# A change to a kernel

A Trainium2 kernel in Tile. Each change is traced through the code before it is run; then its result is given, and at the end why.

## The inputs

From the reference program:

~~~python
D_MODEL = 1024
BATCH = 1
SEQ = 1024
DEPTH = 2
N_META = 16
N_A_LAYERS = DEPTH // 2
N_B_LAYERS = DEPTH - N_A_LAYERS
NORM_EPS = 1e-6
GDN_QK_HEADS = 8
GDN_V_HEADS = 16
GDN_DK = 128
GDN_DV = 128
GDN_CONV = 4
GDN_CHUNK = 64
GDN_QK_W = GDN_QK_HEADS * GDN_DK
GDN_V_W = GDN_V_HEADS * GDN_DV
GDN_CONV_W = 2 * GDN_QK_W + GDN_V_W
GDN_IN_W = GDN_CONV_W + GDN_V_W + 2 * GDN_V_HEADS
MLA_HEADS = 16
MLA_NOPE = 128
MLA_ROPE = 64
MLA_V = 128
MLA_Q_RANK = 256
MLA_KV_RANK = 128
MLA_QK = MLA_NOPE + MLA_ROPE
MLA_V_W = MLA_HEADS * MLA_V
MLA_IN_W = MLA_Q_RANK + MLA_V_W
ROPE_THETA = 10000.0
Q_BLOCK = 128
kernel_name = "yoco_gdn_mla_hybrid"
_drawn_inputs = setup_inputs
def setup_inputs(seed: int = 0) -> dict:
    key = jax.random.key(seed)
    ks = jax.random.split(key, 20)
    nrm = lambda k, shape, s: jax.random.normal(k, shape, jnp.float32) * s
    gain = lambda k, shape: 1.0 + 0.02 * jax.random.normal(k, shape, jnp.float32)
    dt = jnp.exp(jax.random.uniform(ks[5], (N_A_LAYERS, GDN_V_HEADS), jnp.float32,
                                    math.log(1e-3), math.log(1e-1)))
    return {
        "x": nrm(ks[0], (BATCH, SEQ, D_MODEL), 1.0),
        "meta_tokens": nrm(ks[1], (N_META, D_MODEL), 1.0),
        "pre_norm": gain(ks[2], (DEPTH, D_MODEL)),
        "post_norm": gain(ks[3], (DEPTH, D_MODEL)),
        "gdn_w_in": nrm(ks[4], (N_A_LAYERS, D_MODEL, GDN_IN_W), D_MODEL ** -0.5),
        "gdn_conv_w": nrm(ks[6], (N_A_LAYERS, GDN_CONV, GDN_CONV_W), GDN_CONV ** -0.5),
        "gdn_a_log": jnp.log(jax.random.uniform(ks[7], (N_A_LAYERS, GDN_V_HEADS), jnp.float32, 1.0, 16.0)),
        "gdn_dt_bias": dt + jnp.log(-jnp.expm1(-dt)),
        "gdn_out_norm": gain(ks[8], (N_A_LAYERS, GDN_DV)),
        "gdn_w_out": nrm(ks[9], (N_A_LAYERS, GDN_V_W, D_MODEL), GDN_V_W ** -0.5),
        "kv_norm": gain(ks[10], (D_MODEL,)),
        "kv_w_down": nrm(ks[11], (D_MODEL, MLA_KV_RANK + MLA_ROPE), D_MODEL ** -0.5),
        "kv_latent_norm": gain(ks[12], (MLA_KV_RANK,)),
        "kv_w_up": nrm(ks[13], (MLA_KV_RANK, MLA_HEADS * (MLA_NOPE + MLA_V)), MLA_KV_RANK ** -0.5),
        "mla_w_in": nrm(ks[14], (N_B_LAYERS, D_MODEL, MLA_IN_W), D_MODEL ** -0.5),
        "mla_q_latent_norm": gain(ks[15], (N_B_LAYERS, MLA_Q_RANK)),
        "mla_w_q_up": nrm(ks[16], (N_B_LAYERS, MLA_Q_RANK, MLA_HEADS * MLA_QK), MLA_Q_RANK ** -0.5),
        "mla_w_out": nrm(ks[17], (N_B_LAYERS, MLA_V_W, D_MODEL), MLA_V_W ** -0.5),
    }
def setup_inputs(seed=0):
    import zlib
    import numpy as np
    out = dict(_drawn_inputs(seed))
    spreads = {}
    factors = {'post_norm': 2.744,
     'gdn_out_norm': 2.943,
     'kv_norm': 4.772,
     'kv_latent_norm': 4.028,
     'mla_q_latent_norm': 8.0}
    for name, (base, spread) in spreads.items():
        noise = np.random.default_rng([zlib.crc32(name.encode()), seed]).standard_normal(out[name].shape)
        drawn = base * np.exp(spread * noise) if base else spread * noise
        out[name] = __import__('jax').numpy.asarray(drawn.astype(out[name].dtype))
    for name, factor in factors.items():
        out[name] = (out[name] * factor).astype(out[name].dtype)
    return out
~~~

## The kernel

This version passes the check below. Parts that the changes do not touch are left out, as marked.

~~~python
import math
import numpy as np
import concourse.bass as bass
import concourse.tile as tile
from concourse import mybir
F32 = mybir.dt.float32
F32R = mybir.dt.float32r
I32 = mybir.dt.int32
AF = mybir.ActivationFunctionType
ALU = mybir.AluOpType
AX = mybir.AxisListType
PSUM = bass.MemoryType.PSUM
DRAM = bass.MemoryType.DRAM
P = 128
L = 1040
NM = 16
D = 1024
KT = 8
EPS = 1e-6
# ... lines 20 to 26 stand in the diff
    ident = (r == c)
    ut = (r <= c)
    mneg = np.where(r <= c, 0.0, -1e30)
    bd32 = (r // 32 == c // 32)
    cmask = np.where(r >= c, 0.0, -1e30)
    cm = np.concatenate([ident, ut, mneg, bd32, cmask], 1).astype(np.float32)
    inv = (np.float32(10000.0) ** (-np.arange(0, 64, 2, dtype=np.float32) / np.float32(64))).astype(np.float32)
    ang = (np.arange(L, dtype=np.float32)[:, None] * inv[None, :]).astype(np.float32)
    cs = np.concatenate([np.cos(ang), np.sin(ang)], 1).astype(np.float32)
    rope = np.zeros((128, 9, 64), np.float32)
    rope[:16, 0] = cs[:16]
    rope[:, 1:] = cs[16:].reshape(8, 128, 64).transpose(1, 0, 2)
    return {"c_masks": cm, "c_rope": rope.reshape(128, 576)}
def build(nc, tc, A, out, dbg=None):
    dbg = dbg or {}
    act, dve, pool, pe, sp = nc.scalar, nc.vector, nc.gpsimd, nc.tensor, nc.sync
    def f(ap):
        return ap.bitcast(F32)
    def split_load(hi, lo, raw, src):
        sp.dma_start(raw, src)
        split(hi, lo, raw)
    def split(hi, lo, src):
        act.copy(hi, src)
        dve.tensor_tensor(lo, src, f(hi), op=ALU.subtract)
    def mm(out_, l, r, start, stop):
        pe.matmul(out_, l, r, start=start, stop=stop)
    def mm3(out_, pairs):
        n = len(pairs)
        for i, ((lh, ll), (rh, rl)) in enumerate(pairs):
            mm(out_, lh, rh, i == 0, False)
            mm(out_, lh, rl, False, False)
            mm(out_, ll, rh, False, i == n - 1)
    def mm_tok(pt, gh, gl, n, wh, wl, k):
        if n >= 32:
            mm(pt[:n], gh[:, :n], wh, k == 0, False)
            mm(pt[:n], gh[:, :n], wl, False, False)
            mm(pt[:n], gl[:, :n], wh, False, k == 15)
        else:
            mm(pt[:2 * n], gh[:, :2 * n], wh, k == 0, False)
            mm(pt[:n], gh[:, :n], wl, False, k == 15)
    def fold(pl, pt):
        sm = pl.tile([P, 512], F32, name="ojunk", bufs=1)
        act.copy(sm[:32], pt[:32])
# ... lines 70 to 109 left out
        dve.tensor_scalar(onh, vp[:, ON:ON + 1], 0.5, None, op0=ALU.mult)
    def newton_rsqrt(e, y, v, t):
        e.tensor_scalar(y.bitcast(I32), v.bitcast(I32), -0.5, float(0x5F3759DF), op0=ALU.mult, op1=ALU.add)
        for _ in range(3):
            e.tensor_tensor(t, v, y, op=ALU.mult)
            e.tensor_tensor(t, t, y, op=ALU.mult)
            e.tensor_scalar(t, t, -0.5, 1.5, op0=ALU.mult, op1=ALU.add)
            e.tensor_tensor(y, y, t, op=ALU.mult)
    def rstd(pl, dst, ss, width, e=None):
        e = e or pool
        n = ss.shape[0]
        v = pl.tile([P, 1], F32, name="rv", bufs=2)[:n]
        t = pl.tile([P, 1], F32, name="rt_", bufs=2)[:n]
        e.tensor_scalar(v, ss, 1.0 / width, EPS, op0=ALU.mult, op1=ALU.add)
        e.tensor_scalar(dst.bitcast(I32), v.bitcast(I32), -0.5, -554047172.0, op0=ALU.mult, op1=ALU.add)
        c = -2.0 ** (-13.0 / 27.0)
        for _ in range(3):
            e.tensor_scalar(t, v, dst, dst, op0=ALU.mult, op1=ALU.mult)
            e.tensor_scalar(dst, t, -3.0 * c * c, dst, op0=ALU.add, op1=ALU.mult)
            c = -2.0 * c ** 3
    h_es = contextlib.ExitStack()
    hp = h_es.enter_context(tp_(name="hp", bufs=1))
    w1a, w1pts, w1pair = [], [], [None, None]
    G1TAGS = ((("zs", L, 2), ("vT", L, 1), ("gcb", 800, 1)), (("zs", L, 2), ("tu", 1056, 1), ("bm", 1056, 1)))
    def w1_tile(k):
        if k % 2 == 0:
            w1pair[:] = [hp.tile([P, L], F32R, name=f"{nm}{k // 2}", tag=f"{nm}{k // 2}") for nm in ("hsh", "hsl")]
        return [x[:, (k % 2) * 512:(k % 2) * 512 + 512] for x in w1pair]
    p_es = contextlib.ExitStack()
    with contextlib.ExitStack() as g_es:
        wp = g_es.enter_context(tp_(name="wp", bufs=2))
        ps = p_es.enter_context(tp_(name="ps", bufs=1, space=PSUM))
        hsh, hsl = [[hp.tile([P, L], F32R, name=f"{nm}{k}", tag=f"{nm}{k}") for k in range(KT)] for nm in ("hsh", "hsl")]
        gp = g_es.enter_context(tp_(name="gp", bufs=1))
        def proj_part(pt, hi, lo, k, n0, n):
            xh, xl = hsh[k][:, n0:n0 + n], hsl[k][:, n0:n0 + n]
            mm(pt[:, :n], hi, xh, k == 0, False)
            mm(pt[:, :n], hi, xl, False, False)
            mm(pt[:, :n], lo, xh, False, k == KT - 1)
# ... lines 149 to 155 stand in the diff
                    t0, tn = TOK[c]
                    tag = next(xtags)
                    if tag == "MT":
                        xw = gp.tile([P, 8, 2, 128], F32, name="xt", tag=tag, bufs=2).rearrange("p a b c -> p (a b c)")
                        xt = xw[:, :D]
                    elif tag == "mt":
                        xt = xw[:, D:]
                    elif tag:
                        xt = gp.tile([P, L], F32, name="xt", tag=tag, bufs=2)[:, :D]
                    else:
                        xt = xpool.tile([P, D], F32, name="xt", bufs=5)
                    sp.dma_start(xt[:tn], A["meta_tokens"] if c == 0 else A["x"][t0 - 16:t0 - 16 + tn])
                    if c == 0:
                        junk = gp.tile([P, L], F32, name="junk", tag="vT", bufs=1)[:, :D]
                    ss, rs = stats[:, c:c + 1], stats[:, 16 + c:17 + c]
                    act.activation(junk[:tn], xt[:tn], AF.Square, accum_out=ss[:tn])
                    rstd(gp, rs[:tn], ss[:tn], D, dve if c in (1, 3, 6, 8) else pool)
                    dve.tensor_scalar(xt[:tn], xt[:tn], rs[:tn], None, op0=ALU.mult)
                    xts.append(xt)
            w_in = A["gdn_w_in"][0].rearrange("(k p) c -> p k c", p=P)
# ... lines 176 to 182 stand in the diff
                pool.tensor_tensor(hl[1], raw, f(hl[0]), op=ALU.subtract)
                first_w.append(hl)
            first_pts = [ps.tile([P, 512], F32, name="pt", tag="proj", bufs=3) for _ in NCH]
            for pi, (n0, n, cs) in enumerate(NCH):
                for d in range(KT):
                    pt = ps.tile([P, 512], F32, name="pt", **dict(zip(("tag", "bufs"), next(xbanks))))
                    for c in cs:
                        t0, tn = TOK[c]
                        xt = xts[c]
                        pe.transpose(pt[:, t0 - n0:t0 - n0 + tn], xt[:tn, d * 128:(d + 1) * 128], ident[:tn, :tn])
                    act.activation(hsh[d][:, n0:n0 + n], pt[:, :n], AF.Copy, scale=vecs[:, PN0 + d:PN0 + d + 1])
                    dve.scalar_tensor_tensor(hsl[d][:, n0:n0 + n], pt[:, :n], vecs[:, PN0 + d:PN0 + d + 1],
                                             f(hsh[d][:, n0:n0 + n]), op0=ALU.mult, op1=ALU.subtract)
                for k in range(KT):
                    hi, lo = first_w[k // 2]
                    proj_part(first_pts[pi], hi[:, k % 2], lo[:, k % 2], k, n0, n)
        hq = g_es.enter_context(tp_(name="hq", bufs=1))
        ngct = gp.tile([P, 9, 16], F32, name="ngct")
        egc = gp.tile([P, 9, 16], F32, name="egc")
        egl = gp.tile([P, 9, 16], F32, name="egl")
# ... lines 203 to 209 stand in the diff
        sp.dma_start(rowp[:, 0], A["gdn_dt_bias"][0].partition_broadcast(P))
        sp.dma_start(rowp[:, 1], A["gdn_a_log"][0].partition_broadcast(P))
        ea = gp.tile([P, 16], F32, name="ea")
        act.activation(ea, rowp[:, 1], AF.Exp)
        ba = gp.tile([P, 1056], F32, name="ba", tag="bm", bufs=1)[:64, :L]
        for (n0, n, _) in NCH:
            pt = ps.tile([P, 512], F32, name="pt", tag="tr", bufs=1)
            for k in range(KT):
                parts = [(pt[:64, :n], wb2[:, k], hsh[k][:, n0:n0 + n]), (pt[:32, :n], wb2[:, k, 0:32], hsl[k][:, n0:n0 + n])]
                for i, (o, wx, x) in enumerate(parts if k < KT - 1 else parts[::-1]):
                    mm(o, wx, x, k == i == 0, k == KT - 1 and i == 1)
            act.copy(ba[:, n0:n0 + n], pt[:64, :n])
        bs = gp.tile([P, 8, 2, 128], F32, name="bs", tag="MT", bufs=2).rearrange("p a b c -> p (a b c)")
        gcr = gp.tile([P, 1056], F32, name="gcr", tag="tu", bufs=1)[:16, :L]
        small_at = iter(range(0, 2048, 144))
        t = lambda nm: bs[:, (i_ := next(small_at)):i_ + 144].rearrange("p (c x) -> p c x", c=9)
        gt = t("gt")
        def decay_steps():
            tb = ps.tile([P, 8, 64], F32, name="tb", tag="tr", bufs=1)
            tb0 = ps.tile([P, 512], F32, name="tb0", tag="tp", bufs=4)
            for c, (t0, tn) in enumerate(TOK):
                pe.transpose(tb[:, c - 1] if c else tb0[:16, 0:64], ba[:, t0:t0 + tn], ident[:64, :64])
            bt = bs[:, 1760:2048].rearrange("p (c x) -> p c x", c=9)
            pool.memset(bt, 0.0)
            act.copy(bt[:16, 0], tb0[:16, 32:64])
            act.copy(bt[:, 1:], tb[:, :, 32:64])
            dve.tensor_tensor(bt[:16, 0], bt[:16, 0], tb0[:16, 0:32], op=ALU.add)
            dve.tensor_tensor(bt[:, 1:], bt[:, 1:], tb[:, :, 0:32], op=ALU.add)
            bb, aa = bt[:, :, 0:16], bt[:, :, 16:32]
            ya, spa, na, e, u, l, d, w = [t(x) for x in ("ya", "spa", "na", "e", "u", "l", "d", "w")]
            act.activation(beta, bb, AF.Tanh, scale=0.5)
            dve.tensor_scalar(beta, beta, 0.5, 0.5, op0=ALU.mult, op1=ALU.add)
            dve.tensor_tensor(ya, aa, rowp[:, 0:1].broadcast_to([P, 9, 16]), op=ALU.add)
            dve.scalar_tensor_tensor(na, ya, -1.0, ya, op0=ALU.mult, op1=ALU.min)
            act.activation(e, na, AF.Exp)
            dve.tensor_scalar(u, e, 1.0, None, op0=ALU.add)
            act.activation(l, u, AF.Ln)
            dve.tensor_scalar(d, u, -1.0, None, op0=ALU.add)
            dve.tensor_scalar(w, d, 0.0, None, op0=ALU.is_equal)
# ... lines 249 to 268 left out
            for (n0, n, cs) in NCH:
# ... lines 270 to 273 left out
                act.copy(gcr[:, n0:n0 + n], pr[:16, :n])
# ... lines 275 to 278 left out
        KQ_LATE = 4
        K0, K02 = 4, 2
        OUTL, SCL = 14, 9
        OUT7, SC7 = 14, 9
        MRATE, BRATE, NFILL, N0, STAGES, N7 = 1.0, 1.2, 77, 86, 5, 64
        ZP, XP = (), ()
        MPRIO, TPRIO, RPRIO, WPRIO = 0, 0, 0, 0
        D1, D2 = 3, 6
        def shifted(gen, by):
            while True:
                tc.cur_priority += by
                n = next(gen, gen)
                tc.cur_priority -= by
                if n is gen:
                    return
                yield
        def later(n, fn, soon=True):
            late.append([n, fn, soon])
        def tick(flush=False):
            for e in list(late):
                e[0] -= 1
            while True:
                due = [e for e in late if e[0] <= 0 or flush and e[2]]
                if not due:
                    break
                e = min(due, key=lambda e: e[0])
                late.remove(e)
                e[1]()
        decays = decay_steps()
        later(D1, lambda: next(decays))
        later(D2, lambda: next(decays, None))
        vcol = lambda i: 2 * QKW + i * 128
        zcol = lambda i: 4096 + i * 128
        order = [0, vcol(0), vcol(1), QKW + 128]
        for g in range(7):
            order += [(g + 1) * 128, zcol(2 * g), zcol(2 * g + 1), vcol(2 * g + 2), vcol(2 * g + 3)]
            if g < 6:
                order += [QKW + (g + 2) * 128]
        order += [zcol(14), zcol(15)]
# ... lines 318 to 332 stand in the diff
                wready.append((nx, hi, lo))
            nx, hi, lo = wready.pop(0)
            assert nx == (col, kq)
            return hi, lo
        def proj_gen(col, evac):
            pts = [ps.tile([P, 512], F32, name="pt", tag="proj", bufs=3) for _ in NCH]
            for kq in range(4):
                hi, lo = next_weights(col, kq)
                for (n0, n, _), pt in zip(NCH, pts):
                    if n0:
                        yield
                    for j in range(2):
                        proj_part(pt, hi[:, j], lo[:, j], 2 * kq + j, n0, n)
                yield
            for i, (n0, n, _) in enumerate(NCH):
                evac(pts, i, n0, n)
# ... lines 349 to 355 stand in the diff
                    pn = NCH[i - 1][1]
                    act.copy(xp[:, 0:3], pts[i - 1][:, pn - 3:pn])
                act.copy(xp[:, 3:3 + n], pts[i][:, :n])
                o = new(i)
                dst.append(o)
                act.activation(o, pts[i][:, :n], AF.Copy, scale=wc(3))
                for j in (2, 1, 0):
                    dve.scalar_tensor_tensor(o, xp[:, j:j + n], wc(j), o, op0=ALU.mult, op1=ALU.add)
                t = gp.tile([P, 400], F32, name="tanh", bufs=3)
                act.activation(t[:, :n], o, AF.Tanh)
                dve.scalar_tensor_tensor(o, t[:, :n], 1.0, o, op0=ALU.add, op1=ALU.mult)
            return ev
        def conv_gen(col, ct, dst, new):
            yield from proj_gen(col, conv_ev(ct, dst, new))
        def chunk(src, c):
            i = [c in cs for _, _, cs in NCH].index(True)
            t0, n = TOK[c]
            return src[i][:, t0 - NCH[i][0]:t0 - NCH[i][0] + n]
        def tok_stats(src, ss, tok, cc):
            tp = ps.tile([P, 512], F32, name="tp", tag="tr", bufs=1)
            for i, c in enumerate(cc):
                t0, tn = TOK[c]
                pe.transpose(tp[:tn, i * 128:(i + 1) * 128], chunk(src, c), ident)
            n = TOK[cc[0]][1]
            if tok is not None:
                kt = hq.tile([P, len(cc), 128], F32, name=f"ktok{cc[0]}", bufs=2)
                act.copy(kt[:n].rearrange("p c d -> p (c d)"), tp[:n, :128 * len(cc)])
                tok.update({c: kt[:, i] for i, c in enumerate(cc)})
            for i, c in enumerate(cc):
                jk = gp.tile([P, 128], F32, name="jk", bufs=1)
                act.activation(jk[:n], tp[:n, i * 128:(i + 1) * 128], AF.Square, accum_out=ss[:n, c:c + 1])
        def small(nm):
            return gp.tile([P, 9], F32, name=nm, bufs={"rki": 3, "vk": 1, "tk": 1}.get(nm, 2))
        def piece(nm):
            return lambda i: hq.tile([P, NCH[i][1]], F32, name=f"{nm}{i}", bufs=2)
        def fill_k(g):
            s = st[g]
            s["k"] = kT = []
            if g:
# ... lines 395 to 430 left out
        def fill_m(g):
# ... lines 432 to 446 left out
                for h in range(2):
                    pool.tensor_tensor(gcv[:, h], gcv[:, h], mneg.unsqueeze(1).broadcast_to([P, nb, 128]), op=ALU.add)
                for c in cs:
                    t0, n = TOK[c]
                    AT = gp.tile([P, 2, 128], F32, name="AT", bufs=16) if c else gp.tile([16, 2, 16], F32, name="AT0", bufs=2)
                    s["AT"].append(AT)
                    Dc = AT[:n, :, :n]
                    for h in range(2):
                        act.activation(Dc[:, h], gcb[:n, h, t0 - n0:t0 - n0 + n], AF.Exp, bias=ngct[:n, c, 2 * g + h:2 * g + h + 1])
                    kk = ps.tile([P, 2, 128], F32, name="kk", tag="tp", bufs=4)
                    mm(kk[:n, 0, :n], chunk(kT, c), chunk(kT, c), True, True)
                    mm(kk[:n, 1, :n], chunk(kT, c), chunk(qT, c), True, True)
                    for h in range(2):
                        m_ = mtm[:, h] if c == 0 else MT[:, c - 1, h]
                        dve.scalar_tensor_tensor(m_, kk[:n, 0, :n], sc[:n, c, h:h + 1], Dc[:, h], op0=ALU.mult, op1=ALU.mult)
                        dve.scalar_tensor_tensor(Dc[:, h], kk[:n, 1, :n], sc[:n, c, h:h + 1], Dc[:, h], op0=ALU.mult, op1=ALU.mult)
                    yield
            for b in range(4):
                sl = slice(32 * b, 32 * b + 32)
                sp.dma_start(scr[:, b].rearrange("x j i -> j x i"), MT[sl].rearrange("p c h i -> p (c h) i")[:, :, sl])
            sp.dma_start(scr0.rearrange("h j i -> j h i"), mtm)
            def diag(x):
                x = x.rearrange("p (e x) -> p e x", e=2)[:, :, 0:512]
                return x.rearrange("p e (a b) -> p e a b", a=16)[:, :, :, 0:16]
            bm = gp.tile([P, 1056], F32, name="bm", bufs=1)[:65]
            sp.dma_start(bm[0:64, 0:1024], scr.rearrange("x b j i -> (x b) (j i)"))
            for h in range(2):
                sp.dma_start(diag(bm)[64:65, h], scr0[h].unsqueeze(0))
            yield
            tu = gp.tile([P, 1056], F32, name="tu", bufs=1)[:65]
            bd, T = diag(bm), diag(tu)
            pool.memset(tu, 0.0)
            pool.memset(tu[:, 0:1056:33], 1.0)
            dve.tensor_scalar(T[:, :, 1, 0:1], bd[:, :, 0, 1:2], -1.0, None, op0=ALU.mult)
            for i in range(2, 16):
                pr = gp.tile([P, 800], F32, name="pr", tag="gcb", bufs=1)[:65]
                prv = pr[:, 0:2 * i * i].rearrange("p (h c j) -> p h c j", h=2, c=i)
                dve.tensor_tensor(prv, T[:, :, 0:i, 0:i].rearrange("p h j c -> p h c j"),
                                  bd[:, :, 0:i, i].unsqueeze(2).broadcast_to([65, 2, i, i]), op=ALU.mult)
# ... lines 486 to 491 stand in the diff
            pr = gp.tile([P, 800], F32, name="pr", tag="gcb", bufs=1)
            halves = itertools.cycle((pr[:64],))
            for x, (i, w) in enumerate(((0, 4), (4, 4), (8, 4), (12, 3), (15, 1))):
                n = i + w
                prv = next(halves)[:, 0:16 * w * n].rearrange("p (i j c) -> p i j c", i=w, j=16)
                (pool if x in ZP else dve).tensor_tensor(prv, T32[:, 16 + i:16 + n, 16:16 + n].unsqueeze(2).broadcast_to([64, w, 16, n]),
                                                         Ct[:, :, 0:n].unsqueeze(1).broadcast_to([64, w, 16, n]), op=ALU.mult)
                dve.tensor_reduce(zb[:, i:n], prv, axis=AX.X, op=ALU.add)
                yield
            for x, (j, w) in enumerate(((0, 3), (3, 3), (6, 4), (10, 6))):
                n = 16 - j
                prv = next(halves)[:, 0:16 * w * n].rearrange("p (i j c) -> p i j c", i=16, j=w)
                (pool if x in XP else dve).tensor_tensor(prv, zb[:, :, j:16].unsqueeze(2).broadcast_to([64, 16, w, n]),
# ... lines 505 to 512 stand in the diff
            s["trow"] = [x.rearrange("(x b) (i j) -> (b i) x j", b=4, i=32) for x in (tscr[0, :64], tscr[1, :64])]
            s["tum"] = tum = gp.tile([16, 2, 16], F32, name="tum", bufs=2)
            for h in range(2):
                sp.dma_start(tum[:, h], tscr[1, 64, 512 * h:512 * h + 512].rearrange("(i j) -> i j", i=16)[:, 16 * h:16 * h + 16])
            yield
        def fill_v(g):
            s = st[g]
            s["v"] = {}
            for h in range(2):
                vT = gp.tile([P, L], F32, name="vT", bufs=1)
                vp = [vT[:, n0:n0 + n] for n0, n, _ in NCH]
                vT = []
                yield from conv_gen(vcol(2 * g + h), 16 + 2 * g + h, vT, vp.__getitem__)
                for i, cc in enumerate(BATCH):
                    later(KQ_LATE + 2 * i, lambda h=h, vT=vT, cc=cc: v_tokens(g, h, vT, cc))
                yield
        def v_tokens(g, h, vT, cc):
            s = st[g]
            tp = ps.tile([P, 512], F32, name="tp", tag="tr", bufs=1)
            for i, c in enumerate(cc):
                t0, tn = TOK[c]
                pe.transpose(tp[:tn, i * 128:(i + 1) * 128], chunk(vT, c), ident)
            n = TOK[cc[0]][1]
            for i, c in enumerate(cc):
                s["v"][c, h] = v = gp.tile([P, 128], F32, name="vt", bufs=19)
                act.activation(v[:n], tp[:n, i * 128:(i + 1) * 128], AF.Copy, scale=s["rki"][:n, c:c + 1])
        def fill_z(g):
            s = st[g]
            s["z"] = []
            for h in range(2):
                z = []
                def ev(pts, i, n0, n):
                    if g == 7:
                        z.append(hq.tile([P, n], F32, name=f"z{i}", tag=f"{'kq'[h]}{i}", bufs=2))
                    elif i == 0:
                        zt = gp.tile([P, L], F32, name="zs", bufs=2)
                        z.extend(zt[:, a:a + m] for a, m, _ in NCH)
                    t = gp.tile([P, 400], F32, name="tanh", bufs=3)
                    act.activation(t[:, :n], pts[i][:, :n], AF.Tanh, scale=0.5)
# ... lines 552 to 574 left out
        def t_half(g, half):
            s = st[g]
            MT = s["MT"][:, 4 * half:4 * half + 4].rearrange("p c h i -> p (c h) i")
            u, tq, w = hold["u"][half], hold["tq"], hold["w"]
            wf = w.rearrange("p x j -> p (x j)")
            ym, ub = [wf[0:64, a:a + 256].rearrange("p (x j) -> p x j", j=32) for a in (0, 256)]
            y3s = w[64:128]
            y = ps.tile([64, 8, 32], F32, name="y", tag="tp", bufs=4)
            for x in range(8):
                for p in range(2):
                    k = slice(64 * p, 64 * p + 32)
                    mm(y[32 * p:32 * p + 32, x], MT[k, x, 64 * p + 32:64 * p + 64], tq[k, x, 0:32], True, True)
            yield
            act.activation(ym, y, AF.Copy, scale=-1.0)
            z = ps.tile([96, 8, 32], F32, name="z", tag="tp", bufs=4)
            for x in range(8):
                mm(z[32:64, x], ub[0:32, x], ym[0:32, x], True, True)
                for p in range(2):
                    k = slice(32 * p, 32 * p + 32)
                    mm(z[64 * p:64 * p + 32, x], ym[k, x], ub[k, x], True, True)
            yield
            dve.tensor_copy(tq[32:64, :, 0:32], z[32:64])
            dve.tensor_copy(u[0:32, :, 32:64], z[0:32])
            act.copy(u[64:96, :, 96:128], z[64:96])
            y3 = ps.tile([P, 8, 64], F32, name="y3", tag="tp", bufs=4)
            for x in range(8):
                mm(y3[64:128, x], MT[0:64, x, 64:128], tq[0:64, x], True, True)
            yield
            act.activation(y3s, y3[64:128], AF.Copy, scale=-1.0)
            z3 = ps.tile([64, 8, 64], F32, name="z3", tag="tp", bufs=4)
            for x in range(8):
                mm(z3[:, x], y3s[:, x], u[64:128, x, 64:128], True, True)
            yield
            act.copy(u[0:64, :, 64:128], z3)
            s["U"].update({4 * half + 1 + i: u[:, 2 * i:2 * i + 2] for i in range(4)})
            yield
        def rec_chunk(g, c):
# ... lines 612 to 635 left out
            act.copy(x[:n], xps[:n])
# ... lines 637 to 641 left out
            if c == 0:
                act.copy(Sn, sps)
# ... lines 644 to 655 left out
            if c == 0:
                act.copy(o[:n], oq[:n, 1])
# ... lines 658 to 669 left out
                jk = gp.tile([P, 128], F32, name="jk", bufs=1)
                act.activation(jk[:n], o[:n, h], AF.Square, accum_out=s["oss"][:n, i, h:h + 1])
            s["o"].append(o)
            if c == NCH[ci][2][-1]:
                gate(g, ci, s["o"], s["oss"])
        def gate(g, ci, os_, oss):
            s = st[g]
            n0, nn, cs = NCH[ci]
            nc_ = len(cs)
            v = gp.tile([P, 4, 2], F32, name="ov", bufs=2)
            y = gp.tile([P, 4, 2], F32, name="oy", bufs=3)
            t = gp.tile([P, 4, 2], F32, name="ot", bufs=2)
            pool.tensor_scalar(v[:, :nc_], oss[:, :nc_], 1.0 / 128.0, None, op0=ALU.mult)
            pool.tensor_tensor(v[:, :nc_], v[:, :nc_], s["q2e"][:, cs[0]:cs[0] + nc_].unsqueeze(2).broadcast_to([P, nc_, 2]), op=ALU.add)
            newton_rsqrt(pool, y[:, :nc_], v[:, :nc_], t[:, :nc_])
            def scale():
                for i, c in enumerate(cs):
                    n = TOK[c][1]
                    pool.tensor_tensor(os_[i][:n], os_[i][:n], y[:n, i].unsqueeze(2).broadcast_to([n, 2, 128]), op=ALU.mult)
                later(OUT7 if g == 7 else OUTL, lambda: out_(0), False)
            def out_(h):
                if len(s["z"]) < 2:
                    later(3, lambda: out_(h), False)
                    return
                tp = ps.tile([P, 512], F32, name="tp", tag="tr", bufs=1)
                for i, c in enumerate(cs):
                    t0, n = TOK[c]
                    pe.transpose(tp[:, t0 - n0:t0 - n0 + n], os_[i][:n, h], ident[:n, :n])
                gt_ = gp.tile([P, 400], F32, name="gt_", tag="tanh", bufs=3)
                dve.scalar_tensor_tensor(gt_[:, :nn], tp[:, :nn], onh, s["z"][h][ci], op0=ALU.mult, op1=ALU.mult)
                r0 = (2 * g + h) % 4 * 128
                (pool if g == 7 else sp).dma_start(g1scr[(2 * g + h) // 4][r0:r0 + 128, n0:n0 + nn], gt_[:, :nn])
                s["gated"] = s.get("gated", 0) + 1
                if h == 0:
                    later(3, lambda: out_(1), False)
            later(SC7 if g == 7 else SCL, scale, False)
        def w1_first():
            def load(kk):
                for k in (2 * kk, 2 * kk + 1):
# ... lines 709 to 722 stand in the diff
                    gh, gl = [gg[:, i:i + 256].bitcast(F32R).rearrange("p (k t) -> p k t", k=2) for i in (0, 256)]
                    if n < 32:
                        gl = gh[:, :, n:2 * n]
                    split(gh[:, :, :n], gl[:, :, :n], raw[:, :, :n])
                    gs.append((gh, gl, n))
                return gs
            gs = load(0)
            yield
            w1pts.extend(ps.tile([P, 512], F32, name="pt", tag="proj", bufs=3) for _ in range(3))
            for kk in range(8):
                if kk < 7:
                    while kk == 6 and st[7].get("gated", 0) < 2:
                        yield
                    nxt = load(kk + 1)
                for j in range(2):
                    k = 2 * kk + j
                    wh, wl = w1a[k]
                    for (gh, gl, n), pt in zip(gs, w1pts):
                        mm_tok(pt, gh[:, j], gl[:, j], n, wh, wl, k)
                        yield
                gs = nxt
# ... lines 744 to 750 stand in the diff
                split(gh, gl, raw)
                return gh, gl
            gs = [load4(0), load4(1)]
            pt = ps.tile([P, 512], F32, name="pt", tag="tp", bufs=4)
            w1pts.append(pt)
            for kk in range(8):
                gh, gl = gs.pop(0)
                if kk < 6:
                    gs.append(load4(kk + 2))
                for j in range(2):
                    mm_tok(pt, gh[:, j], gl[:, j], n, *w1a[2 * kk + j], 2 * kk + j)
                    yield
        def fills(g):
            if g < 7:
                yield from fill_q(g + 1)
                beside = itertools.chain(fill_z(g), fill_v(g + 1), fill_k(g + 2) if g < 6 else ())
                owed = 1.0
                for i, _ in enumerate(shifted(fill_m(g + 1), MPRIO)):
                    owed += MRATE if i < 9 else BRATE
                    while owed >= 1.0:
                        next(beside, None)
                        yield
                        owed -= 1.0
                yield from beside
            else:
                yield from fill_z(g)
                yield from w1_first()
        for _ in itertools.chain(fill_k(0), fill_q(0)):
            tick()
        m, v = fill_m(0), itertools.chain(fill_v(0), fill_k(1))
        while True:
            r = [next(m, 1) for _ in range(1)] + [next(v, 1) for _ in range(1)]
            tick()
            if all(r):
                break
        t_places()
        t_load(0, 0)
        for g in range(8):
            nfill = N0 if g == 0 else NFILL if g < 7 else N7
            fl_ = fills(g)
            st[g].setdefault("U", {})[0] = st[g]["tum"]
            tick(True)
# ... lines 793 to 805 stand in the diff
                    tg = t_half(g + 1, 0)
                tg = shifted(tg, TPRIO)
                rg = shifted(rec_chunk(g, c), RPRIO)
                for _ in range(STAGES):
                    next(tg, None)
                    next(rg, None)
                    stages += 1
                    while done * 9 * STAGES < stages * nfill:
                        next(fl_, None)
                        tick()
                        done += 1
                assert next(tg, None) is None and next(rg, None) is None
            while next(fl_, 1) is None:
                tick()
                done += 1
        while late:
            tick()
    def bank(tag, bufs):
        return ps.tile([P, 512], F32, name="b_" + tag, tag=tag, bufs=bufs)
    def weights(pl, w, c0, c1, place, got={}):
        got = dict(got)
        def get(k):
            if k not in got:
                raw = pl.tile([P, c1 - c0], F32, name="wraw", bufs=3 if c0 == 0 else 2)
                sp.dma_start(raw, w[k * 128:(k + 1) * 128, c0:c1])
                hi, lo = place(k)
                split(hi, lo, raw)
                got[k] = hi, lo
            return got[k]
        return get
    GROUPS = ((0, 1), (2,), (3,), (4,), (5,), (6,), (7,), (8,))
    hz_es = contextlib.ExitStack()
    w1_es = contextlib.ExitStack()
    w1p = w1_es.enter_context(tp_(name="w1", bufs=1))
    def w1_part(ti, pt):
        n = TOK[ti][1]
        if ti == 0:
            fold(w1p, pt)
        dve.tensor_tensor(ya(ti)[:n], pt[:n], postb[:n, :512], op=ALU.mult)
# ... lines 845 to 855 left out
    class Gated:
# ... lines 857 to 863 left out
        def fetch(self):
            while self.todo and self.held + len(self.todo[0][2]) <= 4:
# ... lines 866 to 890 left out
    def load_wg(src, w, gcol, hi, lo, raw):
        raw = raw.rearrange("p (k c) -> p k c", k=KT)
        sp.dma_start(raw, src.rearrange("(k p) c -> p k c", p=P))
        for k in range(KT):
            gk = vecs[:, gcol + k:gcol + k + 1]
            act.activation(hi[:, k, :w], raw[:, k], AF.Copy, scale=gk)
            dve.scalar_tensor_tensor(lo[:, k, :w], raw[:, k], gk, f(hi[:, k, :w]), op0=ALU.mult, op1=ALU.subtract)
        return hi, lo
    gated = Gated(w1p, rows1, tuple((ti,) for ti in range(4, 9)) + GROUPS)
    hz = hz_es.enter_context(tp_(name="hz", bufs=1, side="right"))
    h2 = {0: [hz.tile([P, KT, 528], F32R, name=f"h2a{x}") for x in "hl"]}
    ya04 = hz.tile([P, 8, 512], F32, name="ya04", tag="h2bl")
    ya58 = w1p.tile([P, 4, 512], F32, name="ya58")
    kvraw = hz.tile([P, KT, 512], F32, name="kvraw", tag="h2bh").rearrange("p k c -> p (k c)")[:, :KT * 192]
    def ya(ti):
        return ya04[:, ti] if ti < 5 else ya58[:, ti - 5]
    def h2_at(ti):
        if ti > 4 and 1 not in h2:
            h2[1] = [hz.tile([P, KT, 512], F32R, name=f"h2b{x}") for x in "hl"]
        return *h2[ti > 4], TOK[ti][0] - 528 * (ti > 4)
    kv_es = contextlib.ExitStack()
    kvw = kv_es.enter_context(tp_(name="kvp", bufs=1, side="right")).tile([P, 2, KT, 192], F32R, name="kvw")
# ... lines 913 to 1027 left out
    def kv_tile(c):
# ... lines 1029 to 1031 left out
        mm3(pt[:n, :192], [((xh[:, k, a0:a0 + n], xl[:, k, a0:a0 + n]), (kvw[:, 0, k], kvw[:, 1, k])) for k in range(KT)])
        kc = kcs[:, c % 8]
        act.copy(kc[:n, :192], pt[:n, :192])
# ... lines 1035 to 1061 left out
        act.copy(krh[:, t0:t0 + n], tp[:, 128:128 + n])
# ... lines 1063 to 1065 left out
    def cq_weights():
        qq = lq.tile([P, 2, KT, 256], F32R, name="qq", tag="qr")
        qw.extend(load_wg(w2[:, 0:256], 256, PN1, qq[:, 0], qq[:, 1], zp.tile([P, KT * 256], F32, name="raw2")))
# ... lines 1069 to 1072 left out
    def cq_tile(c):
# ... lines 1074 to 1077 left out
        mm3(pt[:, :256], [((xh[:, k, a0:a0 + n], xl[:, k, a0:a0 + n]), (qwh[:, k], qwl[:, k])) for k in range(KT)])
        kc = qw[2][:, c - 1]
        act.copy(kc, pt[:, :256])
# ... lines 1081 to 1105 left out
    def gate2_weights(j, kq):
        col = 256 + j * 128
        raw = zp.tile([P, 2, 128], F32, name="raw3", bufs=3)
        sp.dma_start(raw, w2[kq * 256:(kq + 1) * 256, col:col + 128].rearrange("(k p) c -> p k c", p=P))
        hi = zp.tile([P, 2, 128], F32R, name="whi3", bufs=3)
        lo = zp.tile([P, 2, 128], F32R, name="wlo3", bufs=3)
        for i in range(2):
            gk = vecs[:, PN1 + 2 * kq + i:PN1 + 2 * kq + i + 1]
            act.activation(hi[:, i], raw[:, i], AF.Copy, scale=gk)
            dve.scalar_tensor_tensor(lo[:, i], raw[:, i], gk, f(hi[:, i]), op0=ALU.mult, op1=ALU.subtract)
        return hi, lo
    def gate2_gen():
        steps = [(j, kq) for j in range(16) for kq in range(4)]
        nxt = gate2_weights(0, 0)
        for i_, (j, kq) in enumerate(steps):
            hi, lo = nxt
# ... lines 1122 to 1125 left out
            for hf in range(2):
                a0 = 16 * (1 - hf)
                for i in range(2):
                    k = 2 * kq + i
                    xh, xl = (x[:, k, a0:a0 + 512] for x in h2[hf])
                    mm(pts[hf], hi[:, i], xh, k == 0, False)
                    mm(pts[hf], hi[:, i], xl, False, False)
                    mm(pts[hf], lo[:, i], xh, False, k == KT - 1)
# ... lines 1134 to 1141 left out
    def prep4(hg):
        raw = lp.tile([P, 2, 4, 64], F32, name="wrr", bufs=1)
        for k in range(2):
            sp.dma_start(raw[:, k], wq[:, k, 4 * hg:4 * hg + 4, 128:192])
        hi = lp.tile([P, 2, 256], F32R, name="wrh", bufs=1)
        lo = lp.tile([P, 2, 256], F32R, name="wrl", bufs=1)
        split(hi, lo, raw.rearrange("p k h e -> p k (h e)"))
        qr = (lq if hg % 2 == 0 else box["ap"]).tile([P, 8, 4, 2, 64], F32, name="qr", bufs=1)
        for c in range(8):
            pt = bank("tr", 3)
            mm3(pt[:, :256], [((cqh[:, k, c * 128:(c + 1) * 128], cql[0][:, k, c * 128:(c + 1) * 128]),
                               (hi[:, k], lo[:, k])) for k in range(2)])
            qx = lp.tile([P, 4, 2, 32], F32, name="qx", bufs=2)
            act.copy(qx.rearrange("p h a b -> p (h a b)"), pt[:, :256])
# ... lines 1156 to 1167 left out
    def prep(h, qr):
        s = {}
        raw = lp.tile([P, 2, 128], F32, name="wqr", bufs=1)
# ... lines 1171 to 1183 left out
        act.copy(wt, tp[:, :384])
# ... lines 1185 to 1195 left out
        for hf in range(2):
# ... lines 1197 to 1200 left out
            act.copy(qs[:, sl], tp)
# ... lines 1202 to 1224 left out
    with contextlib.ExitStack() as a_es:
# ... lines 1226 to 1277 left out
        def pv_gen(h, s, qg, ps4):
            pv = bank("pv", 1)
            nkb = 4 * qg + 5
            def tsplit(kb):
# ... lines 1282 to 1284 left out
                if kb == 0:
# ... lines 1286 to 1288 left out
                    act.copy(pth, tp)
# ... lines 1290 to 1344 left out
        def w2_load():
# ... lines 1346 to 1354 left out
            for k, (hi, lo) in w2k.items():
                split_load(hi, lo, raw[:, k], A["mla_w_out"][0][k * 128:(k + 1) * 128])
# ... lines 1357 to 1362 left out
        while pos < ahead(0):
# ... lines 1364 to 1366 left out
        for i, (h, qg) in enumerate(units):
# ... lines 1368 to 1370 left out
            elif qg == 1 and h < 14:
# ... lines 1372 to 1381 left out
            for j, _ in enumerate(pv_gen(h, heads[h], qg, weights_of[h, qg]["p"])):
# ... lines 1383 to 1386 left out
                while (pos - base) * steps < (goal - base) * (j + 1) and next(sc, 1) is None:
# ... lines 1388 to 1392 left out
            while pos < goal and next(sc, 1) is None:
# ... lines 1394 to 1405 left out
    with tp_(name="w2", bufs=1) as w2p:
# ... lines 1407 to 1449 left out
        while live:
# ... lines 1451 to 1460 left out
def kernel(**inputs):
    import concourse.bacc as bacc
    from concourse.bass_utils import run_bass_kernel_spmd
    nc = bacc.Bacc("TRN2", target_bir_lowering=False, num_devices=1, dynamic_dma_scratch_size=DMASCR)
# ... lines 1465 to 1476 left out
~~~

## The check

Each version is built for the chip and then run in the instruction-level simulator with its race detector on. The run must end, and the outputs must be finite and agree with the reference within bounds. A version can fail by a data race, a semaphore race, a deadlock, NaN or inf, wrong values, a read of memory that it has not written, or a refusal by the build. The simulator fills memory that was never written with NaN and refuses most reads of bytes that still belong to an earlier tile. Tile gives a tile its slot at its first write; tiles of one tag take their slots in the order in which the code first writes them, while other ready work may be reordered; a deadlock over slots is found when the kernel is built.

## Change 1, to the kernel above

~~~diff
--- before.py
+++ after.py
@@ -20,7 +20,7 @@
 TOK = [(0, 16)] + [(16 + 128 * c, 128) for c in range(8)]
 NCH = [(0, 400, (0, 1, 2, 3)), (400, 384, (4, 5, 6)), (784, 256, (7, 8))]
 QKW, VW = 1024, 2048
-DMASCR = 16384
+DMASCR = 8192
 def const_arrays():
     i = np.arange(128)
     r, c = i[:, None], i[None, :]
@@ -149,7 +149,7 @@
         xtags = iter(("MT", "mt", "zs", "zs", "", "", "", "", ""))
         with tp_(name="xp", bufs=1) as xpool:
             xts = []
-            stats = gp.tile([P, 403], F32, name="stats", tag="xpad", bufs=2)
+            stats = gp.tile([P, 403], F32, name="stats", tag="xpad", bufs=3)
             xbanks = iter([('tp', 4), ('tp', 4), ('tp', 4), ('tp', 4), ('tp', 4), ('tp', 4), ('tp', 4), ('tp', 4), ('tp', 4), ('tp', 4), ('tp', 4), ('tp', 4), ('tp', 4), ('tp', 4), ('tp', 4), ('tp', 4), ('tp', 4), ('tp', 4), ('tp', 4), ('tp', 4), ('tp', 4), ('tp', 4), ('tp', 4), ('tp', 4)])
             for (n0, n, cs) in NCH:
                 for c in cs:
@@ -176,7 +176,7 @@
             first_w = []
             first_t = [gp.tile([P, 1024], F32, name="wf", tag=f"u{x}", bufs=1).bitcast(F32R) for x in range(2)]
             for kq in range(4):
-                raw = wp.tile([P, 2, 128], F32, name="raw", bufs=3)
+                raw = wp.tile([P, 2, 128], F32, name="raw", bufs=4)
                 sp.dma_start(raw, w_in[:, 2 * kq:2 * kq + 2, QKW:QKW + 128])
                 hl = [first_t[x][:, 256 * kq:256 * kq + 256].rearrange("p (k c) -> p k c", k=2) for x in range(2)]
                 act.copy(hl[0], raw)
@@ -203,7 +203,7 @@
         egd = gp.tile([P, 9, 16], F32, name="egd")
         beta = gp.tile([P, 9, 16], F32, name="beta")
         wb2 = gp.tile([P, 1056], F32R, name="wb2", tag="tu", bufs=1)[:, :512].rearrange("p (k c) -> p k c", k=KT)
-        wb = wp.tile([P, KT, 32], F32, name="wb", tag="raw", bufs=3)
+        wb = wp.tile([P, KT, 32], F32, name="wb", tag="raw", bufs=4)
         sp.dma_start(wb, w_in[:, :, 6144:6176])
         split(wb2[:, :, 0:32], wb2[:, :, 32:64], wb)
         rowp = gp.tile([P, 2, 16], F32, name="rowp")
@@ -318,15 +318,15 @@
         wseq = iter([(col, kq) for col in order for kq in range(4)])
         wready = []
         def next_weights(col, kq):
-            while len(wready) < 2:
+            while len(wready) < 3:
                 nx = next(wseq, None)
                 if nx is None:
                     break
                 tc.cur_priority += WPRIO
-                raw = wp.tile([P, 2, 128], F32, name="raw", bufs=3)
+                raw = wp.tile([P, 2, 128], F32, name="raw", bufs=4)
                 sp.dma_start(raw, w_in[:, 2 * nx[1]:2 * nx[1] + 2, nx[0]:nx[0] + 128])
-                hi = wp.tile([P, 2, 128], F32R, name="whi", bufs=3)
-                lo = wp.tile([P, 2, 128], F32R, name="wlo", bufs=3)
+                hi = wp.tile([P, 2, 128], F32R, name="whi", bufs=4)
+                lo = wp.tile([P, 2, 128], F32R, name="wlo", bufs=4)
                 act.copy(hi, raw)
                 pool.tensor_tensor(lo, raw, f(hi), op=ALU.subtract)
                 tc.cur_priority -= WPRIO
@@ -349,7 +349,7 @@
         def conv_ev(ct, dst, new):
             wc = lambda i: wcv[:, i * 32 + ct:i * 32 + ct + 1]
             def ev(pts, i, n0, n):
-                xp = gp.tile([P, 403], F32, name="xpad", bufs=2)
+                xp = gp.tile([P, 403], F32, name="xpad", bufs=3)
                 if i == 0:
                     pool.memset(xp[:, 0:3], 0.0)
                 else:
@@ -486,6 +486,8 @@
                 dve.tensor_reduce(T[:, :, i, 0:i], prv, axis=AX.X, op=ALU.add, negate=True)
                 if i in (4, 6, 8, 9, 10, 11, 12, 13, 14, 15):
                     yield
+            bmt, tut = bm[:, 0:1024].rearrange("p (j i) -> p j i", j=32), tu[:, 0:1024].rearrange("p (i j) -> p j i", i=32)
+            act.copy(bmt[:, 0:16, 0:16], tut[:, 0:16, 0:16])
             T32 = tu[:64, 0:1024].rearrange("p (i j) -> p i j", i=32)
             zb = bm[:64, 512:768].rearrange("p (i j) -> p i j", i=16)
             Ct = bm[:64, 0:1024].rearrange("p (j i) -> p j i", j=32)[:, 0:16, 16:32]
@@ -505,8 +507,9 @@
                                                          T32[:, j:16, j:j + w].rearrange("p c j -> p j c").unsqueeze(1).broadcast_to([64, 16, w, n]),
                                                          op=ALU.mult)
                 dve.tensor_reduce(T32[:, 16:32, j:j + w], prv, axis=AX.X, op=ALU.add, negate=True)
+                act.copy(bmt[:, j:j + w, 16:32], tut[:, j:j + w, 16:32])
                 yield
-            act.copy(bm[:, 0:1024].rearrange("p (j i) -> p j i", j=32), tu[:, 0:1024].rearrange("p (i j) -> p j i", i=32))
+            act.copy(bmt[:, 16:32], tut[:, 16:32])
             tscr = dpool.tile([2, 65, 1024], F32, name="tscr", bufs=2)
             sp.dma_start(tscr[0], tu[:, 0:1024])
             sp.dma_start(tscr[1], bm[:, 0:1024])
@@ -709,14 +712,14 @@
                     w1a.append(w1_tile(k))
                     hi, lo = w1a[-1]
                     for j in range(2):
-                        raw = wp.tile([P, 2, 128], F32, name="raw", bufs=3).rearrange("p a b -> p (a b)")
+                        raw = wp.tile([P, 2, 128], F32, name="raw", bufs=4).rearrange("p a b -> p (a b)")
                         sl = slice(256 * j, 256 * j + 256)
                         sp.dma_start(raw, A["gdn_w_out"][0][k * 128:(k + 1) * 128, sl])
                         act.copy(hi[:, sl], raw)
                         dve.tensor_tensor(lo[:, sl], raw, f(hi[:, sl]), op=ALU.subtract)
                 gs = []
                 for (t0, n), (tag, w_, nb) in zip(TOK[:3], G1TAGS[kk % 2]):
-                    raw = wp.tile([P, 2, 128], F32, name="raw", bufs=3)
+                    raw = wp.tile([P, 2, 128], F32, name="raw", bufs=4)
                     r0 = kk % 2 * 256
                     sp.dma_start(raw[:, :, :n], g1scr[kk // 2][r0:r0 + 256, t0:t0 + n].rearrange("(k p) t -> p k t", p=P))
                     gg = gp.tile([P, w_], F32, name="gg", tag=tag, bufs=nb)
@@ -744,7 +747,7 @@
             t0, n = TOK[3]
             big = gp.tile([P, 8, 2, 128], F32, name="gbig", tag="MT", bufs=2).rearrange("p a b c -> p (a b c)")
             def load4(kk):
-                raw = wp.tile([P, 2, 128], F32, name="raw", bufs=3)
+                raw = wp.tile([P, 2, 128], F32, name="raw", bufs=4)
                 r0 = kk % 2 * 256
                 sp.dma_start(raw, g1scr[kk // 2][r0:r0 + 256, t0:t0 + n].rearrange("(k p) t -> p k t", p=P))
                 gh, gl = [big[:, i:i + 256].bitcast(F32R).rearrange("p (k t) -> p k t", k=2) for i in (kk % 4 * 512, kk % 4 * 512 + 256)]
@@ -793,13 +796,13 @@
             done = stages = 0
             for c in range(9):
                 tg = iter(())
-                if c == 0 == g:
-                    tg = t_half(0, 0)
+                if c == 0 and g < 2:
+                    tg = t_half(g, 0)
                 elif c == 1:
                     t_load(g, 1)
                 elif c == 3:
                     tg = t_half(g, 1)
-                elif c == 7 and g < 7:
+                elif c == 7 and 0 < g < 7 or c == 8 and g == 0:
                     st[g + 1]["U"] = {}
                     t_load(g + 1, 0)
                 elif c == 8 and g < 7:
~~~

### Trace

1. The hunks in order.
- `DMASCR` 16384 to 8192: the dynamic DMA scratch is halved.
- Tag `xpad` in `gp`: bufs 2 to 3 (`stats`, `xp`).
- Tag `raw` in `wp`: bufs 3 to 4 at six sites; `whi`, `wlo` 3 to 4; `next_weights` fills `wready` to 3.
- `fill_m`: new views `bmt`, `tut`; the single transposing `act.copy` from `tu` to `bm` becomes one early copy, four copies in the j loop and one final copy.
- Main loop: `t_half(g, 0)` now runs at c == 0 for g = 0 and 1; for g == 0 `t_load(1, 0)` moves from c == 7 to c == 8.

2. Does SBUF still fit? Growth per partition: `xpad` 403·4 = 1612 B, padded to 1632 B; `raw`, `whi`, `wlo` 2·128·4 = 1024 B each, 3072 B. The sum is 4704 B. The scratch gives back 8192 B, so the net use falls by 3488 B. `wb` is 8·32·4 = 1024 B, the slot size of `raw`. Space is not the fault.

3. Is the smaller scratch enough? The Trainium skill, Debugging Trainium Hangs, lists too many descriptors for the carveout on the Pool queue as a cause of hangs. The printed Pool DMA is `(pool if g == 7 else sp).dma_start(g1scr[...][r0:r0 + 128, n0:n0 + nn], gt_[:, :nn])`: 128 rows of at most 400 contiguous fp32, so 128 read and 128 write descriptors of 16 B, 2 KiB a side. Six such DMAs exist (3 chunks, 2 heads), spread by `later`. A ring lies across 16 partitions of 8 KiB. This is small against the ring; Pool DMAs in omitted lines cannot be counted.

4. Do the tags agree on bufs? Printed `raw` sites in `wp`: `first_w`, `wb`, `next_weights`, two in `w1_first`, `load4`; all six now say 4. `xpad` has two printed sites, both 3. `wraw` and `raw3` are other tags.

5. Can the deeper prefetch exhaust slots? First call: pairs 0, 1, 2 are written, pair 0 popped. Second call: pair 3 is written, pair 1 popped; the matmuls of pair 0 were already issued by `proj_part`. Call m writes pair m+2 in the slot of pair m−2, whose readers are issued two calls earlier. Four slots cover it. On the last calls `nx is None` breaks the loop, and `assert nx == (col, kq)` holds because the order is unchanged. Each `raw` is read at once by `act.copy` and the subtract, so it frees without a later dependency.

6. Where do the new copies land in `bm`? `bmt[p, j, i]` is element 32j + i, and receives `tu[32i + j]`. The views in use:
- `bd = diag(bm)`: half 0 is rows 0:16, columns 0:16; half 1 starts at 528 = 16·32 + 16, rows 16:32, columns 16:32.
- `Ct`: rows 0:16, columns 16:32.
- `zb = bm[:64, 512:768]`: a packed 16×16 block over rows 16:24, all 32 columns.

The early copy writes `bmt[:, 0:16, 0:16]`, which is `bd` half 0. Its last reader is the i = 15 trip, which precedes the copy in program order; Tile orders the write after it. `Ct` and `zb` are outside these elements. The source `tut[:, 0:16, 0:16]` is `T` half 0, complete after i = 15 and not written later: the j loop writes only `T32[:, 16:32, j:j + w]`.

7. Do the in-loop copies clobber a live operand? Trips (j, w): (0,3), (3,3), (6,4), (10,6) write `bmt` rows 0:3, 3:6, 6:10, 10:16, columns 16:32. That is `Ct`, read only in the zb loop, which has ended. The j loop reads `zb[:, :, j:16]` (elements 512 to 767; the copies stop at 15·32 + 31 = 511) and `T32[:, j:16, j:j + w]`. The source `tut[:, j:j+w, 16:32]` is `tu` rows 16:32, columns j:j+w, the block the `tensor_reduce` just above writes on 64 partitions; partition 64 holds the zeros of `pool.memset(tu, 0.0)`. The final copy writes rows 16:32, over `zb`, after trip (10,6) has read it. Rows 0:16 × 0:16, rows 0:16 × 16:32 and rows 16:32 × 0:32 tile all 1024 elements on 65 partitions, so `tscr[1]` gets the same transpose as before. Shapes match pairwise and ScalarE reads and writes SBUF. This hunk is sound.

8. The main loop before the change, g = 0: c = 0 `t_half(0, 0)`; c = 1 `t_load(0, 1)`; c = 3 `t_half(0, 1)`; c = 7 `st[1]["U"] = {}` and `t_load(1, 0)`; c = 8 `tg = t_half(g + 1, 0)`. After it, at g = 0, c = 8: the condition parses as `(c == 7 and 0 < g < 7) or (c == 8 and g == 0)`, true, so the reset and `t_load(1, 0)` run and the branch `c == 8 and g < 7` is skipped. At g = 1: `st[g].setdefault("U", {})[0] = st[g]["tum"]` adds chunk 0 to the fresh dict, and c = 0 runs `t_half(1, 0)`, which fills `U[1..4]`. It has five yields, `STAGES` is 5, and the update precedes the fifth, so `U[1]` exists before `rec_chunk(1, 1)`. `rec_chunk(1, 0)` needs only `U[0]`. At g = 1, c = 7, `t_load(2, 0)`; c = 8, `t_half(2, 0)`. At g = 7 neither branch fires. Every half is loaded once and solved once.

9. Are the held buffers free at the new times? `hold["tq"]` and `hold["w"]` are shared by both halves. The sequence is `t_half(0, 1)` at c = 3, `t_load(1, 0)` at c = 8, `t_half(1, 0)` at g = 1, c = 0, `t_load(1, 1)` at c = 1: each load follows the solve that used the previous contents. `hold["u"][0]` is read by chunks 1 to 4 of g = 0, all traced before c = 8. `t_load` and `t_places` are left out. The load only moves later, so `s["trow"]` and `s["MT"]` of group 1 have had more fill steps: at c = 8 about 40·86/45, 77 steps, against about 67 at c = 7.

10. Does the later solve hold a slot too long? `MT` has bufs=2. Group 1's `MT` is read through g = 1, c = 3 in both versions, so its life is no longer. `fill_m(2)` takes the slot of group 0. PSUM tag `tp` (4 slots) is now shared at g = 1, c = 0 by `y`, `z`, `y3`, `z3`, `rec_chunk` and, once `fill_m(2)` starts, `kk`; each `t_half` tile is evacuated one stage after its matmuls, so at most two are live from it.

11. Weighing. No printed line yields a race, a stale read or a wrong value. The riskiest new access is `act.copy(bmt[:, j:j + w, 16:32], ...)` into `bm` while `zb` is live; `zb = bm[:64, 512:768]` closes it, since the copies end at element 511. The remaining exposure is the halved scratch and slot ordering in omitted lines. The forecast is a pass.

Verdict before the run: it passes the check (chance of passing: 82 in 100).

### Result

The version passed the check. It also gave the right result on a Trainium2 chip.

## Why change 1 passed

A near version read memory that it had not written, or went out of bounds:

~~~text
RuntimeError: Attempt to read data for sbuf tensor bm_1098 (id: 166) accessed memory that's partially uninitialized
~~~

From that version to this one:

~~~diff
--- before.py
+++ after.py
@@ -508,5 +508,5 @@
                                                          op=ALU.mult)
                 dve.tensor_reduce(T32[:, 16:32, j:j + w], prv, axis=AX.X, op=ALU.add, negate=True)
-                act.copy(bmt[:64, j:j + w, 16:32], tut[:64, j:j + w, 16:32])
+                act.copy(bmt[:, j:j + w, 16:32], tut[:, j:j + w, 16:32])
                 yield
             act.copy(bmt[:, 16:32], tut[:, 16:32])
~~~

The weak place is partition 64 of `bm`. `sp.dma_start(bm[0:64, 0:1024], ...)` fills partitions 0 to 63, but partition 64 gets only its two 16×16 diagonal blocks, from `sp.dma_start(diag(bm)[64:65, h], ...)`. Later `sp.dma_start(tscr[1], bm[:, 0:1024])` reads all 65 partitions. In the kernel before the change, the single whole `act.copy` from `tu` wrote all 1024 elements on every partition and covered the gap.

The three new copies must cover the same set. The early copy writes rows 0:16, columns 0:16, and the final copy writes rows 16:32. Rows 0:16, columns 16:32 come only from `act.copy(bmt[:, j:j + w, 16:32], tut[:, j:j + w, 16:32])`, over 3 + 3 + 4 + 6 = 16 rows. On partition 64 it copies zeros from `pool.memset(tu, 0.0)`.

The near version cut that copy to `[:64]`, which left 16·16 = 256 elements of partition 64 unwritten. The message reports `bm_1098` as "partially uninitialized"; the reader is likely the `tscr[1]` DMA. The deciding rule comes from the message, not a skill page: every byte that such a DMA reads from an SBUF tile must have been written under that tile. The printed consumers skip that block (`trow` takes `:64`, `tum` the diagonal blocks), so the near version would likely give right values on a chip; not run.

The trace in hindsight. Step 7 decided it: the three copies "tile all 1024 elements on 65 partitions", with zeros from the memset on partition 64. The trace never noted that partition 64 of `bm` is loaded only on its diagonal blocks, and step 11 ranked the overlap with `zb` as the chief risk instead of that coverage. Steps 8, 9 and 10 rested on left-out lines (`rec_chunk`, `t_load`, `t_places`, the `MT` allocation in `fill_m`); step 3 assumed the ring size and could not count omitted Pool DMAs. The pass settles the slot ordering and the moved `t_load`; the chip run showed the 8192 B scratch sufficient in that run.

To carry over. When one whole-tile copy is split into pieces, add up the pieces over partitions as well as columns against the widest later read of the tile. Give most care to a partition that the earlier loads fill only in part.
